# A change to a kernel

A Trainium2 kernel in raw Bass. Each change is traced through the code before it is run; then its result is given, and at the end why.

## The inputs

From the reference program:

~~~python
D_MODEL = 2048
BATCH = 1
SEQ = 256
DEPTH = 1
HEAD_DIM = 128
N_HEADS = D_MODEL // HEAD_DIM
H_A = N_HEADS // 2
H_B = N_HEADS - H_A
D_A = H_A * HEAD_DIM
D_B = H_B * HEAD_DIM
D_PROJ = 3 * D_A + 3 * D_B + H_B
DILATED_PATTERNS = ((128, 1), (512, 4), (2048, 16))
NUM_BUCKETS = 32
MAX_DISTANCE = 2048
FOX_BLOCK = 128
D_FF = ((8 * D_MODEL // 3 + 127) // 128) * 128
RMS_EPS = 1e-6
NEG_INF = -1e30
ATTN_SCALE = HEAD_DIM ** -0.5
kernel_name = "hybrid_dilated_fox_macaron"
_drawn_inputs = setup_inputs
def setup_inputs(seed: int = 0) -> dict:
    key = jax.random.key(seed)
    ks = jax.random.split(key, 17)
    f32 = jnp.float32
    def gain(k, shape):
        return (1.0 + 0.02 * jax.random.normal(k, shape)).astype(f32)
    x = jax.random.normal(ks[0], (BATCH, SEQ, D_MODEL), f32)
    ffn1_norm = gain(ks[1], (DEPTH, D_MODEL))
    ffn1_w_in = jax.random.normal(ks[2], (DEPTH, D_MODEL, 2 * D_FF), f32) * D_MODEL ** -0.5
    ffn1_w_out = jax.random.normal(ks[3], (DEPTH, D_FF, D_MODEL), f32) * D_FF ** -0.5
    mix_norm = gain(ks[4], (DEPTH, D_MODEL))
    w_in = jax.random.normal(ks[5], (DEPTH, D_MODEL, D_PROJ), f32) * D_MODEL ** -0.5
    q_norm_a = gain(ks[6], (DEPTH, HEAD_DIM))
    k_norm_a = gain(ks[7], (DEPTH, HEAD_DIM))
    q_norm_b = gain(ks[8], (DEPTH, HEAD_DIM))
    k_norm_b = gain(ks[9], (DEPTH, HEAD_DIM))
    forget_bias = (jnp.linspace(1.0, 4.0, H_B, dtype=f32)[None, :]
                   + 0.1 * jax.random.normal(ks[10], (DEPTH, H_B), f32))
    rel_bias_table = 0.5 * jax.random.normal(ks[11], (NUM_BUCKETS, H_A), f32)
    w_out = jax.random.normal(ks[12], (DEPTH, D_A + D_B, D_MODEL), f32) * (D_A + D_B) ** -0.5
    ffn2_norm = gain(ks[13], (DEPTH, D_MODEL))
    ffn2_w_in = jax.random.normal(ks[14], (DEPTH, D_MODEL, 2 * D_FF), f32) * D_MODEL ** -0.5
    ffn2_w_out = jax.random.normal(ks[15], (DEPTH, D_FF, D_MODEL), f32) * D_FF ** -0.5
    return {"x": x, "ffn1_norm": ffn1_norm, "ffn1_w_in": ffn1_w_in, "ffn1_w_out": ffn1_w_out,
            "mix_norm": mix_norm, "w_in": w_in, "q_norm_a": q_norm_a, "k_norm_a": k_norm_a,
            "q_norm_b": q_norm_b, "k_norm_b": k_norm_b, "forget_bias": forget_bias,
            "rel_bias_table": rel_bias_table, "w_out": w_out, "ffn2_norm": ffn2_norm,
            "ffn2_w_in": ffn2_w_in, "ffn2_w_out": ffn2_w_out}
def setup_inputs(seed=0):
    import zlib
    import numpy as np
    out = dict(_drawn_inputs(seed))
    spreads = {}
    factors = {'ffn1_norm': 6.069,
     'mix_norm': 6.224,
     'q_norm_a': 8.0,
     'k_norm_a': 8.0,
     'q_norm_b': 8.0,
     'k_norm_b': 8.0,
     'ffn2_norm': 7.337}
    for name, (base, spread) in spreads.items():
        noise = np.random.default_rng([zlib.crc32(name.encode()), seed]).standard_normal(out[name].shape)
        drawn = base * np.exp(spread * noise) if base else spread * noise
        out[name] = __import__('jax').numpy.asarray(drawn.astype(out[name].dtype))
    for name, factor in factors.items():
        out[name] = (out[name] * factor).astype(out[name].dtype)
    return out
~~~

## The kernel

This version passes the check below. Parts that the changes do not touch are left out, as marked.

~~~python
import math
from contextlib import ExitStack
import numpy as np
import concourse.bass as bass
from concourse import mybir
P = 128
D_MODEL, SEQ, HEAD_DIM = 2048, 256, 128
D_FF = ((8 * D_MODEL // 3 + 127) // 128) * 128
KT = D_MODEL // P
FT = D_FF // P
TB = SEQ // P
H_A = H_B = 8
N_HEADS = H_A + H_B
D_A = H_A * HEAD_DIM
EPS = 1e-6
SCALE = HEAD_DIM ** -0.5
MASKED = -1e30
NUM_BUCKETS, MAX_DISTANCE = 32, 2048
PATTERNS = ((128, 1), (512, 4), (2048, 16))
VEC = 384
HALF = KT // 2
OUT_TILES = [min(KT, FT - KT * t) for t in range(3)]
RAW_SLOTS, HALF_SLOTS = 3, 4
UNROLL = 6
FFN_IN = [0, 0]
FFN_OUT = [0, 0]
FFN_OUT[0] = 2 * FT
HEADS = FFN_OUT[0] + 3 * KT
W_OUT = HEADS + 3 * N_HEADS
FFN_IN[1] = W_OUT + KT
FFN_OUT[1] = FFN_IN[1] + 2 * FT
END = FFN_OUT[1] + 3 * KT
B_FFN_IN, B_FFN_OUT = [0, 0], [0, 0]
B_FFN_OUT[0] = 2 * FT
B_HEADS = B_FFN_OUT[0] + KT
B_W_OUT = B_HEADS + 3 * N_HEADS
# ... lines 37 to 39 left out
    def __init__(self, off, reg=None, step=0):
        self.off, self.reg, self.step = off, reg, step
    def __add__(self, k):
        return Count(self.off + k, self.reg, self.step)
    def __sub__(self, k):
        return self + (-k)
    def __mul__(self, k):
        return Count(self.off * k, self.reg, self.step * k)
    def __floordiv__(self, k):
        assert self.step % k == 0
        return Count(self.off // k, self.reg, self.step // k)
    def __mod__(self, k):
        assert self.step % k == 0
        return self.off % k
    def exists(self):
        return self.off >= 0
    def value(self):
        return self.off if self.reg is None or not self.step else self.reg * self.step + self.off
def wait(eng, sem, count):
    if isinstance(count, int):
        count = Count(count)
    assert count.reg is None or count.off >= 0
    if count.reg is None and count.off <= 0:
        return
    eng.wait_ge(sem, count.value())
def cols(index, size):
    return bass.ds((index * size).value(), size)
def layer(nc, io, out):
    f32, f32r = mybir.dt.float32, mybir.dt.float32r
    ALU, ACT, AX = mybir.AluOpType, mybir.ActivationFunctionType, mybir.AxisListType
    ctx = ExitStack()
    with ctx:
        base = -(-nc.sbuf_base // 64) * 64
        place = [base]
        def sb(name, shape, dtype=f32):
            size = -(-int(np.prod(shape[1:])) * 4 // 32) * 32
            t = nc.alloc_sbuf_tensor_at(name, shape, dtype, offset=place[0])
            place[0] += size
            return t
# ... lines 79 to 81 left out
        raw = sb("raw", [P, RAW_SLOTS, KT, P])
        whi = sb("whi", [P, HALF_SLOTS, HALF, P], f32r)
        wlo = sb("wlo", [P, HALF_SLOTS, HALF, P], f32r)
        main = sb("main", [P, 2, SEQ])
        total = sb("total", [P, 2, SEQ])
# ... lines 87 to 142 left out
        def ps(name):
            return ctx.enter_context(nc.psum_tensor(name, [P, 512], f32))
# ... lines 145 to 149 left out
        scratch = nc.dram_tensor("bias_vectors", (H_A, P, VEC), f32).ap()
        def sem(name):
            return ctx.enter_context(nc.semaphore(name))
        raw_full = [sem(f"raw_full{s}") for s in range(RAW_SLOTS)]
        weights_hi, weights_lo, weights_used = sem("weights_hi"), sem("weights_lo"), sem("weights_used")
        main_copied, block_summed = sem("main_copied"), sem("block_summed")
        gate_scaled, silu_done, up_scaled, act_done, act_hi, act_ready = (
# ... lines 157 to 179 left out
        vN_psum, vN_ready, logit_psum, logit_ready, max_ready, nmax_ready, exp_ready = (
            sem(n) for n in ("vN_psum", "vN_ready", "logit_psum", "logit_ready", "max_ready", "nmax_ready", "exp_ready"))
        den_ready, rden_ready, prob_ready, probT_psum, probT_ready, o_psum, mix_hi, mix_ready = (
            sem(n) for n in ("den_ready", "rden_ready", "prob_ready", "probT_psum", "probT_ready", "o_psum", "mix_hi", "mix_ready"))
        ost_psum, ost_ready = sem("ost_psum"), sem("ost_ready")
        stored = [sem("stored0"), sem("stored1")]
        def x_tile(j):
            return xT[:, cols(j, SEQ)]
        def x_split(j, part):
            return xs[:, bass.ds(j.value(), 1), part, :].rearrange("p a s -> p (a s)")
        def d_tile(head, lo, hi):
            at = (head // 2 + (H_A if head % 2 else 0)) * (3 * P)
            return dmat[:, bass.ds((at + lo).value(), hi - lo)]
        def mix_tile(head, part):
            at = head // 2 + (H_A if head % 2 else 0)
            return mix[:, bass.ds(at.value(), 1), part, :].rearrange("p a s -> p (a s)")
        def half_tiles(h_in_block):
            t, half = h_in_block // 2, h_in_block % 2
            return min(HALF, OUT_TILES[t] - HALF * half)
        block = ctx.enter_context(nc.Block())
        @block.sync
        def _(sp):
            def piece(n, src, tiles=KT):
                wait(sp, weights_lo, (n - RAW_SLOTS + 1) * 2)
                sp.dma_start(raw[:, n % RAW_SLOTS, 0:tiles, :], src).then_inc(raw_full[n % RAW_SLOTS], 16)
            sp.dma_start(gain_rows[:], io["ffn1_norm"][0].rearrange("(k p) -> k p", p=P)).then_inc(gains_loaded, 16)
            x_rows = io["x"][0].rearrange("(b p) d -> p b d", p=P)
# ... lines 207 to 212 left out
                def in_piece(q, n):
                    c = (q // 2) * P + (D_FF if q % 2 else 0)
                    piece(n, w_in[:, :, bass.ds(c.value(), P)])
# ... lines 216 to 238 left out
        def _(pool):
# ... lines 240 to 255 left out
            def add_square(X, j0):
                wait(pool, x_squared, X + 1)
                if j0:
                    wait(pool, xms_psum, X.off // KT)
                    pool.tensor_copy(ssq[:], xsq[:, X % 2, :]).then_inc(ssq_added, 1)
                else:
                    wait(pool, ssq_added, X)
                    pool.tensor_tensor(ssq[:], ssq[:], xsq[:, X % 2, :], ALU.add).then_inc(ssq_added, 1)
            def x_power(s):
                wait(pool, xms_ready, s + 1)
                pool.tensor_tensor(xrs[:], xms[:], neg_half[:], ALU.pow).then_inc(xrs_ready, 1)
# ... lines 267 to 270 left out
            for s in (1, 2):
                first = KT * (s - 1)
                add_square(Count(first), True)
                add_square(Count(first + 1), False)
                with pool.Fori(0, KT // 2 - 1) as i:
                    for j in range(2):
                        add_square(Count(first + 2 + j, i, 2), False)
                if s == 1:
                    pool.wait_ge(weights_used, 2 * HEADS)
                    pool.wait_ge(vec_stored, 16)
                    pool.dma_start(mult[:], io["c_mult"]).then_inc(mixer_loaded, 16)
# ... lines 282 to 290 left out
        def _(pe):
            mm = nc.tensor.matmul
            def pair(bank, slot, kk, moving, first, last, m=P):
                mm(bank[:, 0:2 * SEQ], whi[:, slot, kk, :], moving.rearrange("p a s -> p (a s)"), start=first, stop=False,
                   skip_group_check=True)
                return mm(bank[:, SEQ:2 * SEQ], wlo[:, slot, kk, :], moving[:, 0, :], start=False, stop=last,
                          skip_group_check=True)
            def half(h, bank, tiles, k0, k_total, moving, before=None):
                wait(pe, weights_lo, h + 1)
                for kk in range(tiles):
                    k = k0 + kk
                    if before:
                        before(k)
                    last = pair(bank, h % HALF_SLOTS, kk, moving[:, k, :, :], k == 0, k == k_total - 1)
                last.then_inc(weights_used, 1)
            def in_block(n, b, moving, before=None, between=None):
                wait(pe, block_summed, b - 1)
                half(n * 2, acc[b % 2], HALF, 0, KT, moving, before)
                if between:
                    between()
                half(n * 2 + 1, acc[b % 2], HALF, HALF, KT, moving, before)
            def out_block(n, b, before=None):
                wait(pe, block_summed, b - 1)
                for h in range(6):
                    half(n * 2 + h, acc[b % 2], half_tiles(h), HALF * h, FT, act, before)
            def x_stats(s):
                wait(pe, ssq_added, KT * s)
                for b in range(TB):
                    last = mm(ps_st[:, b:b + 1], ssq[:, b * P:(b + 1) * P], inv_d[:], start=True, stop=True)
                last.then_inc(xms_psum, 1)
            def x_spread(s):
                wait(pe, xrs_ready, s + 1)
                for b in range(TB):
                    last = mm(ps_bc[:, b * P:(b + 1) * P], xrs[:, b:b + 1].to_broadcast([P, P]), ident[:],
                              start=True, stop=True, skip_group_check=True)
                last.then_inc(rstd_psum, 1)
            pe.wait_ge(gains_loaded, 16)
# ... lines 328 to 336 left out
            def small_products():
                pe.wait_ge(gains2_loaded, 6 * 16)
                pe.wait_ge(gains_ready, 1)
                rows = 2 * KT + 4
                nc.tensor.transpose(ps_st[:, 0:rows], gain_rows2[:], ident[0:rows, 0:rows]).then_inc(gains_psum, 1)
                pe.wait_ge(vec_loaded, 48)
                mm(ps_o[0:H_A, 0:VEC], table[:], one_hot[:], start=True, stop=True).then_inc(vec_psum, 1)
            def ffn_in(u, before, s):
                n, b = FFN_IN[u], B_FFN_IN[u]
                in_block(Count(n), Count(b), xs, before)
                if u:
                    x_stats(s)
                in_block(Count(n + 1), Count(b + 1), xs, between=lambda: x_spread(s))
                with pe.Fori(0, (2 * FT - 2) // UNROLL) as i:
                    for q in range(2, 2 + UNROLL):
                        in_block(Count(n + q, i, UNROLL), Count(b + q, i, UNROLL), xs)
            def tile_ready(first):
                return lambda k: wait(pe, x_ready, first + k + 1)
            small_products()
            ffn_in(0, tile_ready(0), 0)
# ... lines 357 to 361 left out
            def head_stats(H):
                if not H.exists():
                    return
                wait(pe, squared_ready, H * 2 + 2)
                mm(ps_st[:], inv_hr[:].to_broadcast([P, P]), hsq_hi[:, H % 2, :], start=True, stop=False)
                mm(ps_st[:], inv_hr[:].to_broadcast([P, P]), hsq_lo[:, H % 2, :], start=False, stop=True).then_inc(hms_psum, 1)
            def v_turn(H):
                if not H.exists():
                    return
                wait(pe, v_ready, H + 1)
                wait(pe, vN_ready, H)
                for b in range(TB):
                    last = nc.tensor.transpose(ps_v[:, b * P:(b + 1) * P], vT[:, b * P:(b + 1) * P], ident[:])
                last.then_inc(vN_psum, 1)
            def logits(H):
                if not H.exists():
                    return
                wait(pe, qn_ready, H + 1)
                wait(pe, kn_ready, H + 1)
                mm(ps_l[:, 0:P], qn[:, 0:P], kn[:, 0:P], start=True, stop=True, skip_group_check=True)
                mm(ps_l[:, P:3 * P], qn[:, P:2 * P], kn[:], start=True, stop=True,
                   skip_group_check=True).then_inc(logit_psum, 1)
            def prob_turn(H):
                if not H.exists():
                    return
                wait(pe, prob_ready, H + 1)
                for c in range(3):
                    last = nc.tensor.transpose(ps_pt[:, c * P:(c + 1) * P], pnorm[:, c * P:(c + 1) * P], ident[:])
                last.then_inc(probT_psum, 1)
            def weighted(H):
                if not H.exists():
                    return
                wait(pe, probT_ready, H + 1)
                wait(pe, vN_ready, H + 1)
                wait(pe, mix_ready, H)
                mm(ps_o[:, 0:SEQ], vN[:, H % 2, 0, :], probT[:, 0:SEQ], start=True, stop=False, skip_group_check=True)
                mm(ps_o[:, P:SEQ], vN[:, H % 2, 1, :], probT[:, SEQ:3 * P], start=False, stop=True,
                   skip_group_check=True).then_inc(o_psum, 1)
            def forget_product():
                pe.wait_ge(wf_ready, 1)
                for k in range(KT):
                    mm(ps_l[0:H_B, 0:2 * SEQ], wf_hi[:, k, :], xs[:, k, :, :].rearrange("p a s -> p (a s)"),
                       start=k == 0, stop=False, skip_group_check=True)
                    last = mm(ps_l[0:H_B, SEQ:2 * SEQ], wf_lo[:, k, :], xs[:, k, 0, :], start=False, stop=k == KT - 1,
                              skip_group_check=True)
                last.then_inc(f_psum, 1)
            def forget_turn():
                pe.wait_ge(nlf_ready, 1)
                for b in range(TB):
                    last = nc.tensor.transpose(ps_v[:, b * H_B:(b + 1) * H_B], f_tot[:, b * P:(b + 1) * P], ident[0:H_B, 0:H_B])
                last.then_inc(nlfT_psum, 1)
            def forget_sums():
                pe.wait_ge(nlfT_ready, 1)
                pe.wait_ge(mixer_loaded, 5 * 16)
                mm(ps_st[:, 0:H_B], upper[:, 0, 0:P], nlfT[:, 0, :], start=True, stop=True, skip_group_check=True)
                mm(ps_st[:, H_B:2 * H_B], upper[:, 0, P:SEQ], nlfT[:, 0, :], start=True, stop=False, skip_group_check=True)
                mm(ps_st[:, H_B:2 * H_B], upper[:, 1, P:SEQ], nlfT[:, 1, :], start=False, stop=True,
                   skip_group_check=True).then_inc(ncum_psum, 1)
                for h in range(H_B):
                    bank = row_banks[h % 2]
                    wait(pe, d_built, h - 1)
                    mm(bank[:, 0:SEQ], nlfT[:, 0, h:h + 1].to_broadcast([P, P]), upper[:, 0, :], start=True, stop=False,
                       skip_group_check=True)
                    mm(bank[:, P:SEQ], nlfT[:, 1, h:h + 1].to_broadcast([P, P]), upper[:, 1, P:SEQ], start=False, stop=True,
                       skip_group_check=True).then_inc(row_psum, 1)
            def head(n, b, H, before=None, forget=False):
                def stats_at(k):
                    if before:
                        before(k)
                    if k == 2:
                        head_stats(H - 1)
                in_block(n, b, xs, stats_at)
                if forget:
                    x_stats(1)
                    forget_product()
                    x_spread(1)
                in_block(n + 1, b + 1, xs)
                if forget:
                    forget_turn()
                v_turn(H - 1)
                prob_turn(H - 2)
                in_block(n + 2, b + 2, xs)
                if forget:
                    forget_sums()
                logits(H - 1)
                weighted(H - 2)
            for H in range(4):
                head(Count(HEADS + 3 * H), Count(B_HEADS + 3 * H), Count(H), tile_ready(KT) if H == 0 else None, H == 0)
            with pe.Fori(0, N_HEADS // 2 - 2) as i:
                for g in range(2):
                    head(Count(HEADS + 12 + 3 * g, i, 6), Count(B_HEADS + 12 + 3 * g, i, 6), Count(4 + g, i, 2))
            last_head = N_HEADS - 1
            def part(j, tiles, first=False):
                h0 = 2 * (W_OUT + j)
                for k in tiles:
                    if first and k == tiles[0]:
                        wait(pe, block_summed, B_W_OUT + j - 1)
                        wait(pe, weights_lo, h0 + 2)
                    done = pair(acc[(B_W_OUT + j) % 2], (h0 + k // HALF) % HALF_SLOTS, k % HALF, mix[:, k, :, :],
                                first and k == tiles[0], k == KT - 1)
                    if k in (HALF - 1, KT - 1):
                        done.then_inc(weights_used, 1)
            pe.wait_ge(mix_ready, last_head - 3)
            part(0, [0, 1], True)
            head_stats(Count(last_head))
            part(0, [2, 3, 4, 5, 8, 9, 10, 11, 12, 13])
            pe.wait_ge(mix_ready, last_head - 1)
            part(0, [6, 14])
            v_turn(Count(last_head))
            prob_turn(Count(last_head - 1))
            part(1, [0, 1, 2, 3, 4, 5, 6], True)
            weighted(Count(last_head - 1))
            part(1, [8, 9, 10])
            logits(Count(last_head))
            part(1, [11, 12, 13, 14])
            prob_turn(Count(last_head))
            weighted(Count(last_head))
            pe.wait_ge(mix_ready, last_head + 1)
            part(0, [7, 15])
            part(1, [7, 15])
            for j in range(2, 4):
                in_block(Count(W_OUT + j), Count(B_W_OUT + j), mix)
            with pe.Fori(0, (KT - 4) // UNROLL) as i:
                for q in range(4, 4 + UNROLL):
                    in_block(Count(W_OUT + q, i, UNROLL), Count(B_W_OUT + q, i, UNROLL), mix)
            def out_turn(j):
                wait(pe, x_updated, j + 3 * KT + 1)
                wait(pe, ost_ready, j - 1)
                for b in range(TB):
                    last = nc.tensor.transpose(o_banks[j % 2][:, b * P:(b + 1) * P],
                                               x_final[:, j % 2, b * P:(b + 1) * P], ident[:])
                last.then_inc(ost_psum, 1)
            ffn_in(1, tile_ready(2 * KT), 2)
            out_block(Count(FFN_OUT[1]), Count(B_FFN_OUT[1]), lambda k: wait(pe, act_ready, FT + k + 1))
            out_block(Count(FFN_OUT[1] + 3), Count(B_FFN_OUT[1] + 1))
            out_turn(Count(0))
            with pe.Fori(0, KT // 2 - 1) as i:
                for j in range(2):
                    out_block(Count(FFN_OUT[1] + 6 + 3 * j, i, 6), Count(B_FFN_OUT[1] + 2 + j, i, 2))
                    out_turn(Count(1 + j, i, 2))
            out_turn(Count(KT - 1))
        @block.scalar
        def _(act_e):
            A = nc.scalar.activation
            def split(h, tiles=HALF):
                n = h // 2
                slot, first = n % RAW_SLOTS, HALF * (h % 2)
                wait(act_e, raw_full[slot], (n // RAW_SLOTS + 1) * 16)
                wait(act_e, weights_used, h - HALF_SLOTS + 1)
                A(whi[:, h % HALF_SLOTS, 0:tiles, :], raw[:, slot, first:first + tiles, :], ACT.Copy).then_inc(weights_hi, 1)
            def copy_main(b, used):
                wait(act_e, weights_used, used)
                A(main[:, b % 2, :], acc[b % 2][:, 0:SEQ], ACT.Copy).then_inc(main_copied, 1)
            def x_split_hi(X, j):
                wait(act_e, x_updated, X + 1)
                A(x_split(j, 0), x_tile(j), ACT.Copy, scale=gains[:, bass.ds(X.value(), 1)]).then_inc(x_hi, 1)
            def x_square_free(X):
                wait(act_e, ssq_added, X - (KT + 1))
            def x_square(X, j):
                A(xsq[:, X % 2, :], x_tile(j), ACT.Square).then_inc(x_squared, 1)
            def copy_rstd(s):
                wait(act_e, rstd_psum, s + 1)
                A(rstd[:], ps_bc[:, 0:SEQ], ACT.Copy).then_inc(rstd_ready, 1)
            act_e.wait_ge(small_set, 2)
            A(xss4[:, 0, 0:1], inv_h[:], ACT.Square).then_inc(table_warm, 1)
            act_e.wait_ge(table_warm, 1)
            act_e.wait_ge(gains_ready, 1)
            for j in range(KT):
                x_split_hi(Count(j), Count(j))
                if j in (6, 11):
                    split(Count(j // 7))
                if j >= KT // 2:
                    c, b = (j - KT // 2) // TB, j % TB
                    w = D_MODEL // 4
                    act_e.wait_ge(x_loaded[c], 16)
                    A(x_in_sq[:, c, b, :], x_in[:, b, c * w:(c + 1) * w], ACT.Square, accum_out=xss4[:, b, c:c + 1]).then_inc(xss4_ready, 1)
            split(Count(2))
            split(Count(3))
            act_e.wait_ge(f_loaded, 32)
            A(wf_hi[:], wf[:], ACT.Copy).then_inc(wf_hi_ready, 1)
            A(inv_hr[:], inv_h[:], ACT.Copy).then_inc(inv_hr_ready, 1)
            def hidden_early(u, p):
                copy_main(p + B_FFN_IN[u], (p + FFN_IN[u] + 1) * 2)
            def hidden_late(u, p, is_up):
                F = p // 2 + u * FT
                if is_up:
                    wait(act_e, act_done, F + 1)
                    A(act[:, bass.ds((p // 2).value(), 1), 0, :].rearrange("p a s -> p (a s)"), act_f[:], ACT.Copy).then_inc(act_hi, 1)
                else:
                    wait(act_e, gate_scaled, F + 1)
                    A(silu[:], gate[:], ACT.Silu).then_inc(silu_done, 1)
            def out_late(u, j):
                if u == 0:
                    x_square_free(j + KT)
                    x_split_hi(j + KT, j)
                    x_square(j + KT, j)
                else:
                    store(j - 1)
            def store(j):
                if not j.exists():
                    return
                wait(act_e, ost_psum, j + 1)
                wait(act_e, stored[j % 2], (j // 2) * 16)
                A(ost[:, j % 2, :, :], o_banks[j % 2][:, 0:SEQ].rearrange("p (b d) -> p b d", b=TB), ACT.Copy).then_inc(ost_ready, 1)
                wait(act_e, ost_ready, j + 1)
                act_e.dma_start(out[0].rearrange("(b p) d -> p b d", p=P)[:, :, cols(j, P)], ost[:, j % 2, :, :]).then_inc(stored[j % 2], 16)
            def swiglu(u):
                copy_rstd(2 * u)
                with act_e.Fori(0, (2 * FT - 2) // UNROLL) as i:
                    for q in range(2, 2 + UNROLL):
# ... lines 572 to 587 left out
                        out_late(u, Count(0))
                with act_e.Fori(0, KT // 2 - 1) as i:
                    for q in range(UNROLL, 2 * UNROLL):
                        n = Count(FFN_OUT[u] + q, i, UNROLL)
                        j = Count((q - 4) // 3, i, 2)
                        split(n * 2, half_tiles(q % 3 * 2))
                        if q % 3 == 1:
                            copy_main(j + B_FFN_OUT[u], (j * 3 + (FFN_OUT[u] + 3)) * 2)
                        split(n * 2 + 1, half_tiles(q % 3 * 2 + 1))
                        if q % 3 == 1:
                            out_late(u, j)
            def last_out(u):
                copy_main(Count(B_FFN_OUT[u] + KT - 1), Count(FFN_OUT[u] + 3 * KT) * 2)
            swiglu(0)
            def exps(H):
                if not H.exists():
                    return
                wait(act_e, nmax_ready, H + 1)
                for b in range(TB):
                    c = slice(b * P, b * P + (b + 1) * P)
                    last = A(prob[:, c], prob[:, c], ACT.Exp, bias=nmx[:, b:b + 1],
                             **({"accum_out": den[:, b:b + 1]} if H % 2 else {}))
                last.then_inc(exp_ready, 1)
            def copy_vN(H):
                if H.exists():
                    wait(act_e, vN_psum, H + 1)
                    A(vN[:, H % 2, :, :], ps_v[:, 0:SEQ].rearrange("p (b d) -> p b d", b=TB), ACT.Copy).then_inc(vN_ready, 1)
            def copy_probT(H):
                if H.exists():
                    wait(act_e, probT_psum, H + 1)
                    A(probT[:], ps_pt[:, 0:3 * P], ACT.Copy).then_inc(probT_ready, 1)
            def mix_split_hi(H):
                if H.exists():
                    wait(act_e, o_psum, H + 1)
                    A(mix_tile(H, 0), ps_o[:, 0:SEQ], ACT.Copy).then_inc(mix_hi, 1)
            def head_rstd(H):
                if H.exists():
                    wait(act_e, hms_ready, H + 1)
                    A(hrs[:], hms[:], ACT.Ln, scale=-2.0).then_inc(hlog_ready, 1)
                    wait(act_e, hlog_ready, H + 1)
                    A(hrs[:], hrs[:], ACT.Exp, scale=-0.5).then_inc(hrs_guessed, 1)
            def square_hi(H, c):
                wait(act_e, squared, H * 2 + (c + 1))
                A(hsq_hi[:, H % 2, c * SEQ:(c + 1) * SEQ], hsq[:, c, :], ACT.Copy).then_inc(squared_hi, 1)
            def head_slots(H, forget=False):
                n, b = H * 3 + (HEADS + 2), H * 3 + B_HEADS
                used = H * 6 + 2 * (HEADS + 1)
                split(n * 2)
                copy_main(b, used)
                if forget:
                    wait(act_e, f_psum, 1)
                    A(f_main, ps_l[0:H_B, 0:SEQ], ACT.Copy).then_inc(f_copied, 1)
                    copy_rstd(1)
                head_rstd(H - 1)
                split(n * 2 + 1)
                square_hi(H, 0)
                if forget:
                    wait(act_e, f_step, 4)
                    A(f_exp, f_main, ACT.Exp).then_inc(f_exped, 1)
                    wait(act_e, f_exped, 1)
                    A(f_exp, f_exp, ACT.Ln, bias=1.0).then_inc(f_exped, 1)
                split((n + 1) * 2)
                copy_main(b + 1, used + 2)
                if forget:
                    wait(act_e, nlfT_psum, 1)
                    A(nlfT[:], ps_v[:, 0:TB * H_B].rearrange("p (b h) -> p b h", b=TB), ACT.Copy).then_inc(nlfT_ready, 1)
                copy_vN(H - 1)
                copy_probT(H - 2)
                split((n + 1) * 2 + 1)
                square_hi(H, 1)
                split((n + 2) * 2)
                copy_main(b + 2, used + 4)
                mix_split_hi(H - 2)
                split((n + 2) * 2 + 1)
                exps(H - 1)
            split(Count(2 * HEADS))
            split(Count(2 * HEADS + 1))
            split(Count(2 * HEADS + 2))
            last_out(0)
            split(Count(2 * HEADS + 3))
            out_late(0, Count(KT - 1))
            for H in range(4):
                head_slots(Count(H), H == 0)
            with act_e.Fori(0, N_HEADS // 2 - 2) as i:
                for g in range(2):
                    head_slots(Count(4 + g, i, 2))
            last_head = N_HEADS - 1
            head_rstd(Count(last_head))
            copy_vN(Count(last_head))
            copy_probT(Count(last_head - 1))
            exps(Count(last_head))
            mix_split_hi(Count(last_head - 1))
            copy_probT(Count(last_head))
            mix_split_hi(Count(last_head))
            def mixed_slot(n, j):
                split(n * 2)
                copy_main(j + B_W_OUT, (j + (W_OUT + 1)) * 2)
                split(n * 2 + 1)
                x_square_free(j + 2 * KT)
                x_split_hi(j + 2 * KT, j)
                x_square(j + 2 * KT, j)
            for j in range(2):
                mixed_slot(Count(W_OUT + 2 + j), Count(j))
            with act_e.Fori(0, (KT - 4) // UNROLL) as i:
                for q in range(UNROLL):
                    mixed_slot(Count(W_OUT + 4 + q, i, UNROLL), Count(2 + q, i, UNROLL))
            for j in range(2):
                mixed_slot(Count(FFN_IN[1] + j), Count(KT - 2 + j))
            swiglu(1)
            last_out(1)
            store(Count(KT - 2))
            store(Count(KT - 1))
            for s in range(2):
                act_e.wait_ge(stored[s], 16 * KT // 2)
        @block.vector
        def _(dve):
            V = nc.vector
            def split(h, tiles=HALF):
                n = h // 2
                slot, first = n % RAW_SLOTS, HALF * (h % 2)
                wait(dve, weights_hi, h + 1)
                V.tensor_tensor(wlo[:, h % HALF_SLOTS, 0:tiles, :], raw[:, slot, first:first + tiles, :],
                                whi[:, h % HALF_SLOTS, 0:tiles, :].bitcast(f32), ALU.subtract).then_inc(weights_lo, 1)
            def add_halves(b):
                wait(dve, main_copied, b + 1)
                V.tensor_tensor(total[:, b % 2, :], main[:, b % 2, :], acc[b % 2][:, SEQ:2 * SEQ], ALU.add).then_inc(block_summed, 1)
            def scaled(b, dest, done):
                wait(dve, block_summed, b + 1)
                V.tensor_tensor(dest, total[:, b % 2, :], rstd[:], ALU.mult).then_inc(done, 1)
            def x_split_lo(X, j):
                wait(dve, x_hi, X + 1)
                wait(dve, x_updated, X + 1)
                V.scalar_tensor_tensor(x_split(j, 1), x_tile(j), gains[:, bass.ds(X.value(), 1)],
                                       x_split(j, 0).bitcast(f32), ALU.mult, ALU.subtract).then_inc(x_ready, 1)
            def x_mean_square(s):
                wait(dve, xms_psum, s)
                V.tensor_scalar(xms[:], ps_st[:, 0:TB], EPS, None, ALU.add).then_inc(xms_ready, 1)
            dve.wait_ge(gains_psum, 1)
            V.tensor_copy(gains[:, 0:KT], ps_st[:, 0:KT]).then_inc(gains_ready, 1)
            dve.wait_ge(gains_ready, 1)
            for j in range(KT + 1):
                if j < KT:
                    dve.wait_ge(x_psum, j + 1)
                    V.tensor_copy(x_tile(Count(j)), x_banks[j % 4][:, 0:SEQ]).then_inc(x_updated, 1)
                if j > 0:
                    x_split_lo(Count(j - 1), Count(j - 1))
                if j in (7, 12):
                    split(Count(j // 8))
            dve.wait_ge(xss4_ready, 8)
            V.reduce_sum(xss[:], xss4[:], AX.X).then_inc(xss_ready, 1)
            dve.wait_ge(xss_ready, 1)
            V.tensor_scalar(xms[:], xss[:], 1.0 / D_MODEL, EPS, ALU.mult, ALU.add).then_inc(xms_ready, 1)
            split(Count(2))
            split(Count(3))
            dve.wait_ge(gains_psum, 2)
            V.tensor_copy(gains[:, KT:3 * KT + 4], ps_st[:, 0:2 * KT + 4]).then_inc(gains_ready, 1)
            dve.wait_ge(gains_ready, 2)
            for g in range(2):
                q = 3 * KT + 2 * g
                V.scalar_tensor_tensor(gqk[:, g:g + 1], gains[:, q:q + 1], SCALE, gains[:, q + 1:q + 2],
                                       ALU.mult, ALU.mult).then_inc(gqk_ready, 1)
            dve.wait_ge(vec_psum, 1)
            V.tensor_tensor(vec[:], ps_o[0:H_A, 0:VEC], vec_mask[:], ALU.add).then_inc(vec_ready, 1)
            dve.wait_ge(wf_hi_ready, 1)
            V.tensor_tensor(wf_lo[:], wf[:], wf_hi[:].bitcast(f32), ALU.subtract).then_inc(wf_ready, 1)
            def hidden_early(u, p, is_up):
                b, F = p + B_FFN_IN[u], p // 2 + u * FT
                add_halves(b)
                if is_up:
                    scaled(b, up[:], up_scaled)
                    wait(dve, up_scaled, F + 1)
                    wait(dve, silu_done, F + 1)
                    V.tensor_tensor(act_f[:], silu[:], up[:], ALU.mult).then_inc(act_done, 1)
                else:
                    wait(dve, rstd_ready, 2 * u + 1)
                    scaled(b, gate[:], gate_scaled)
            def hidden_late(u, p, is_up):
                if not is_up:
                    return
                F, f = p // 2 + u * FT, p // 2
                wait(dve, act_done, F + 1)
                wait(dve, act_hi, F + 1)
                hi = act[:, bass.ds(f.value(), 1), 0, :].rearrange("p a s -> p (a s)")
                lo = act[:, bass.ds(f.value(), 1), 1, :].rearrange("p a s -> p (a s)")
                V.tensor_tensor(lo, act_f[:], hi.bitcast(f32), ALU.subtract).then_inc(act_ready, 1)
            def add_to_x(b, j, factor, dest=None):
                wait(dve, block_summed, b + 1)
                V.scalar_tensor_tensor(x_tile(j) if dest is None else dest, total[:, b % 2, :], factor, x_tile(j),
                                       ALU.mult, ALU.add).then_inc(x_updated, 1)
            def out_early(u, j):
                b = j + B_FFN_OUT[u]
                add_halves(b)
                add_to_x(b, j, 0.5, x_final[:, j % 2, :] if u else None)
            def out_late(u, j):
                if u == 0:
                    x_split_lo(j + KT, j)
# ... lines 784 to 816 left out
            def square(H, c, source):
                wait(dve, q_ready if c == 0 else k_ready, H + 1)
                V.tensor_tensor(hsq[:, c, :], source, source, ALU.mult).then_inc(squared, 1)
            def square_lo(H, c):
                wait(dve, squared_hi, H * 2 + (c + 1))
                V.tensor_tensor(hsq_lo[:, H % 2, c * SEQ:(c + 1) * SEQ], hsq[:, c, :],
                                hsq_hi[:, H % 2, c * SEQ:(c + 1) * SEQ].bitcast(f32), ALU.subtract).then_inc(squared_ready, 1)
            def head_mean_square(H):
                if H.exists():
                    wait(dve, hms_psum, H + 1)
                    V.tensor_scalar(hms[:], ps_st[:], EPS, -0.5, ALU.add, ALU.mult).then_inc(hms_ready, 1)
            def correct_head_rstd(H):
                if not H.exists():
                    return
                wait(dve, hrs_guessed, H + 1)
                V.tensor_tensor(hcorr[:], hrs[:], hrs[:], ALU.mult).then_inc(hcorr_step, 1)
                wait(dve, hcorr_step, H * 2 + 1)
                V.tensor_tensor(hcorr[:], hcorr[:], hms[:], ALU.mult).then_inc(hcorr_step, 1)
                wait(dve, hcorr_step, H * 2 + 2)
                V.scalar_tensor_tensor(hrs[:], hcorr[:], 1.5, hrs[:], ALU.add, ALU.mult).then_inc(hrs_ready, 1)
            def norm_qk(H):
                if H.exists():
                    wait(dve, hrs_ready, H + 1)
                    V.tensor_tensor(qn[:], qT[:, H % 2, :], hrs[:, 0:SEQ], ALU.mult).then_inc(qn_ready, 1)
                    V.scalar_tensor_tensor(kn[:], kT[:], gqk[:, H % 2:H % 2 + 1], hrs[:, SEQ:2 * SEQ],
                                           ALU.mult, ALU.mult).then_inc(kn_ready, 1)
            def softmax_max(H):
                if not H.exists():
                    return
                wait(dve, logit_psum, H + 1)
                V.tensor_tensor(prob[:], ps_l[:, 0:3 * P], d_tile(H, 0, 3 * P), ALU.add).then_inc(logit_ready, 1)
                wait(dve, logit_ready, H + 1)
                for b in range(TB):
                    last = V.reduce_max(mx[:, b:b + 1], prob[:, b * P:b * P + (b + 1) * P], AX.X)
                last.then_inc(max_ready, 1)
                wait(dve, max_ready, H + 1)
                V.tensor_scalar(nmx[:], mx[:], -1.0, None, ALU.mult).then_inc(nmax_ready, 1)
            def softmax_norm(H):
                if not H.exists():
                    return
                wait(dve, exp_ready, H + 1)
                if H % 2 == 0:
                    for b in range(TB):
                        c = slice(b * P, b * P + (b + 1) * P)
                        last = V.scalar_tensor_tensor(prob[:, c], prob[:, c], 1.0, mult[:, c], ALU.mult, ALU.mult,
                                                      accum_out=den[:, b:b + 1])
                    last.then_inc(den_ready, 1)
                    wait(dve, den_ready, H // 2 + 1)
                V.reciprocal(rden[:], den[:]).then_inc(rden_ready, 1)
                wait(dve, rden_ready, H + 1)
                for b in range(TB):
                    c = slice(b * P, b * P + (b + 1) * P)
                    last = V.tensor_scalar(pnorm[:, c], prob[:, c], rden[:, b:b + 1], None, ALU.mult)
                last.then_inc(prob_ready, 1)
            def mix_split_lo(H):
                if H.exists():
                    wait(dve, mix_hi, H + 1)
                    V.tensor_tensor(mix_tile(H, 1), ps_o[:, 0:SEQ], mix_tile(H, 0).bitcast(f32), ALU.subtract).then_inc(mix_ready, 1)
            def forget_gate():
                wait(dve, f_copied, 1)
                V.tensor_tensor(f_tot, f_main, ps_l[0:H_B, SEQ:2 * SEQ], ALU.add).then_inc(f_step, 1)
                wait(dve, f_step, 1)
                V.tensor_tensor(f_tot, f_tot, rstd[0:H_B, :], ALU.mult).then_inc(f_step, 1)
                wait(dve, f_step, 2)
                V.tensor_scalar(f_tot, f_tot, f_bias[:], None, ALU.add).then_inc(f_step, 1)
                wait(dve, f_step, 3)
                V.scalar_tensor_tensor(f_main, f_tot, -1.0, f_tot, ALU.mult, ALU.min).then_inc(f_step, 1)
                wait(dve, f_step, 4)
                V.tensor_scalar(f_tot, f_tot, -1.0, 0.0, ALU.mult, ALU.max).then_inc(f_step, 1)
            def forget_bias_tiles():
                wait(dve, ncum_psum, 1)
                V.tensor_copy(ncum[:], ps_st[:, 0:TB * H_B].rearrange("p (b h) -> p b h", b=TB)).then_inc(ncum_ready, 1)
                wait(dve, ncum_ready, 1)
                dve.wait_ge(mixer_loaded, 5 * 16)
                for h in range(H_B):
                    wait(dve, row_psum, h + 1)
                    for b in range(TB):
                        lo, hi = b * P, b * P + (b + 1) * P
                        last = V.scalar_tensor_tensor(d_tile(Count(2 * h + 1), lo, hi), row_banks[h % 2][:, 0:(b + 1) * P],
                                                      ncum[:, b, h:h + 1], causal[:, lo:hi], ALU.subtract, ALU.add)
                    last.then_inc(d_built, 1)
                wait(dve, d_built, H_B)
            def head_slots(H, forget=False):
                n, b = H * 3 + (HEADS + 2), H * 3 + B_HEADS
                split(n * 2)
                if forget:
                    x_mean_square(1)
                add_halves(b)
                if forget:
                    wait(dve, rstd_ready, 2)
                scaled(b, qT[:, H % 2, :], q_ready)
                square(H, 0, qT[:, H % 2, :])
                if forget:
                    forget_gate()
                correct_head_rstd(H - 1)
                norm_qk(H - 1)
                split(n * 2 + 1)
                if forget:
                    wait(dve, f_step, 5)
                    wait(dve, f_exped, 2)
                    V.tensor_tensor(f_tot, f_tot, f_exp, ALU.add).then_inc(nlf_ready, 1)
                square_lo(H, 0)
                split((n + 1) * 2)
                add_halves(b + 1)
                wait(dve, kn_ready, H)
                scaled(b + 1, kT[:], k_ready)
                square(H, 1, kT[:])
                split((n + 1) * 2 + 1)
                square_lo(H, 1)
                split((n + 2) * 2)
                add_halves(b + 2)
                scaled(b + 2, vT[:], v_ready)
                if forget:
                    forget_bias_tiles()
                softmax_max(H - 1)
                mix_split_lo(H - 2)
                split((n + 2) * 2 + 1)
                head_mean_square(H)
                softmax_norm(H - 1)
            split(Count(2 * HEADS))
            split(Count(2 * HEADS + 1))
            split(Count(2 * HEADS + 2))
            out_early(0, Count(KT - 1))
            split(Count(2 * HEADS + 3))
            out_late(0, Count(KT - 1))
            for H in range(4):
                head_slots(Count(H), H == 0)
            with dve.Fori(0, N_HEADS // 2 - 2) as i:
                for g in range(2):
                    head_slots(Count(4 + g, i, 2))
            last_head = N_HEADS - 1
            correct_head_rstd(Count(last_head))
            norm_qk(Count(last_head))
            softmax_max(Count(last_head))
            mix_split_lo(Count(last_head - 1))
            softmax_norm(Count(last_head))
            mix_split_lo(Count(last_head))
            def mixed_slot(n, j):
                b = j + B_W_OUT
                split(n * 2)
                add_halves(b)
                add_to_x(b, j, 1.0)
                split(n * 2 + 1)
                x_split_lo(j + 2 * KT, j)
            for j in range(2):
                mixed_slot(Count(W_OUT + 2 + j), Count(j))
            with dve.Fori(0, (KT - 4) // UNROLL) as i:
                for q in range(UNROLL):
                    mixed_slot(Count(W_OUT + 4 + q, i, UNROLL), Count(2 + q, i, UNROLL))
            for j in range(2):
                mixed_slot(Count(FFN_IN[1] + j), Count(KT - 2 + j))
            swiglu(1)
            out_early(1, Count(KT - 1))
def buckets():
    d = np.arange(SEQ, dtype=np.float32)
    exact = NUM_BUCKETS // 2
    large = exact + (np.log(np.maximum(d, np.float32(1)) / np.float32(exact)) / np.float32(math.log(MAX_DISTANCE / exact))
                     * np.float32(NUM_BUCKETS - exact)).astype(np.int32)
    return np.where(np.arange(SEQ) < exact, np.arange(SEQ), np.minimum(large, NUM_BUCKETS - 1))
def constants():
    dist = np.arange(SEQ)
    count = sum(((dist % d == 0) & (dist <= w)).astype(np.float32) for w, d in PATTERNS)
    one_hot = np.zeros((NUM_BUCKETS, VEC), np.float32)
    vec_mask = np.full((H_A, VEC), MASKED, np.float32)
    for d, bucket in enumerate(buckets()):
        if count[d]:
            one_hot[bucket, SEQ - 1 - d] = 1
            vec_mask[:, SEQ - 1 - d] = 0
    p = np.arange(P)[:, None]
    delta = np.concatenate([p - np.arange(P)[None], P + p - np.arange(SEQ)[None]], axis=1)
    c_mult = np.where(delta >= 0, count[np.maximum(delta, 0)], 0).astype(np.float32)
    c_causal = np.where(delta >= 0, 0, MASKED).astype(np.float32)
    j = np.arange(TB)[None, :, None] * P + np.arange(P)[:, None, None]
    c_upper = (j <= np.arange(SEQ)[None, None, :]).astype(np.float32)
    return {"c_one_hot": one_hot, "c_vec_mask": vec_mask, "c_mult": c_mult, "c_causal": c_causal, "c_upper": c_upper}
def kernel(**inputs):
    import concourse.bacc as bacc
    from concourse.bass_utils import run_bass_kernel_spmd
    nc = bacc.Bacc("TRN2", target_bir_lowering=False, num_devices=1)
    arrays = {name: np.ascontiguousarray(a) for name, a in {**inputs, **constants()}.items()}
    io = {name: nc.dram_tensor(name, a.shape, mybir.dt.from_np(a.dtype), kind="ExternalInput").ap() for name, a in arrays.items()}
    out = nc.dram_tensor("out", (1, SEQ, D_MODEL), mybir.dt.float32, kind="ExternalOutput").ap()
    layer(nc, io, out)
    result = run_bass_kernel_spmd(nc, [arrays], core_ids=[0])
    return result.results[0]["out"]
~~~

## The check

Each version is built for the chip and then run in the instruction-level simulator with its race detector on. The run must end, and the outputs must be finite and agree with the reference within bounds. A version can fail by a data race, a semaphore race, a deadlock, NaN or inf, wrong values, a read of memory that it has not written, or a refusal by the build. The simulator fills memory that was never written with NaN and refuses most reads of bytes that still belong to an earlier tile.

## Change 1, to the kernel above

~~~diff
--- before.py
+++ after.py
@@ -451,7 +451,7 @@
                 for g in range(2):
                     head(Count(HEADS + 12 + 3 * g, i, 6), Count(B_HEADS + 12 + 3 * g, i, 6), Count(4 + g, i, 2))
             last_head = N_HEADS - 1
-            def part(j, tiles, first=False):
+            def part(j, tiles, first=False, used=0):
                 h0 = 2 * (W_OUT + j)
                 for k in tiles:
                     if first and k == tiles[0]:
@@ -459,26 +459,29 @@
                         wait(pe, weights_lo, h0 + 2)
                     done = pair(acc[(B_W_OUT + j) % 2], (h0 + k // HALF) % HALF_SLOTS, k % HALF, mix[:, k, :, :],
                                 first and k == tiles[0], k == KT - 1)
-                    if k in (HALF - 1, KT - 1):
-                        done.then_inc(weights_used, 1)
+                if used:
+                    done.then_inc(weights_used, used)
             pe.wait_ge(mix_ready, last_head - 3)
             part(0, [0, 1], True)
             head_stats(Count(last_head))
             part(0, [2, 3, 4, 5, 8, 9, 10, 11, 12, 13])
+            v_turn(Count(last_head))
             pe.wait_ge(mix_ready, last_head - 1)
             part(0, [6, 14])
-            v_turn(Count(last_head))
+            part(1, [0, 1, 2, 3, 4, 5, 6], True)
             prob_turn(Count(last_head - 1))
-            part(1, [0, 1, 2, 3, 4, 5, 6], True)
+            part(1, [8, 9])
             weighted(Count(last_head - 1))
-            part(1, [8, 9, 10])
             logits(Count(last_head))
-            part(1, [11, 12, 13, 14])
+            part(1, [10, 11, 12, 13, 14])
+            pe.wait_ge(mix_ready, last_head)
+            part(0, [7], used=1)
+            part(1, [7])
             prob_turn(Count(last_head))
             weighted(Count(last_head))
             pe.wait_ge(mix_ready, last_head + 1)
-            part(0, [7, 15])
-            part(1, [7, 15])
+            part(0, [15], used=2)
+            part(1, [15], used=1)
             for j in range(2, 4):
                 in_block(Count(W_OUT + j), Count(B_W_OUT + j), mix)
             with pe.Fori(0, (KT - 4) // UNROLL) as i:
@@ -675,8 +678,8 @@
             head_rstd(Count(last_head))
             copy_vN(Count(last_head))
             copy_probT(Count(last_head - 1))
+            mix_split_hi(Count(last_head - 1))
             exps(Count(last_head))
-            mix_split_hi(Count(last_head - 1))
             copy_probT(Count(last_head))
             mix_split_hi(Count(last_head))
             def mixed_slot(n, j):
@@ -947,8 +950,8 @@
             last_head = N_HEADS - 1
             correct_head_rstd(Count(last_head))
             norm_qk(Count(last_head))
+            mix_split_lo(Count(last_head - 1))
             softmax_max(Count(last_head))
-            mix_split_lo(Count(last_head - 1))
             softmax_norm(Count(last_head))
             mix_split_lo(Count(last_head))
             def mixed_slot(n, j):
~~~

### Trace

1. Hunks in diff order.
 - `part` gains `used=0`. The rule `if k in (HALF - 1, KT - 1): done.then_inc(weights_used, 1)` becomes one `then_inc(weights_used, used)` after the loop, on `weights_used`.
 - PE tail: `v_turn(15)` moves before the `mix_ready` 14 wait (`ps_v`, `vT`). `part(1,[0..6],True)` moves before `prob_turn(14)` (`acc[1]`, `ps_pt`). The later part 1 tiles are regrouped as [8,9] and [10..14]. A new `mix_ready` 15 wait lets tile 7 be used early in both parts. Tile 15 comes last with increments 2 and 1.
 - Scalar: `mix_split_hi(14)` moves before `exps(15)`.
 - Vector: `mix_split_lo(14)` moves before `softmax_max(15)`.

2. Numbers: KT=16, FT=43, HEADS=134, W_OUT=182, B_HEADS=102, B_W_OUT=150. Part 0 uses halves 364 and 365 in slots 0 and 1; part 1 uses 366 and 367 in slots 2 and 3. Part 0 accumulates in `acc[0]`, part 1 in `acc[1]`. Every half through 363 is counted before the tail, so `weights_used` is 364 on entry.

3. Do the counts still end right? `part(0,[7],used=1)` gives 365, `part(1,[7])` adds nothing, `part(0,[15],used=2)` gives 367, `part(1,[15],used=1)` gives 368. The old four increments also ended at 368, so the later waits of `mixed_slot` and the loops keep their base.

4. Does any value release a slot too early? `split(368)` needs 365 and overwrites slot 0, which holds part 0 tiles 0 to 7. The last of these is tile 7, which carries the increment. `split(369)` needs 366 and overwrites slot 1; 366 is first met at 367, on tile 15 of part 0. `split(370)` needs 367 and slot 2; part 1 tile 7 was issued before part 0 tile 15, and the Trainium skill's TensorE page says matmuls complete in program order. `split(371)` needs 368, on the last tile. Each release follows its last reader.

5. Does `copy_main` see finished sums? Block 150 waits (0+183)*2 = 366, met at 367 after tile 15 in `acc[0]`. Block 151 waits 368, after tile 15 in `acc[1]`. All increments of `weights_used` come from the PE in order, so no wait can be met by an unordered one. The jump from 365 to 367 skips only the exact value 366, and the wait is `wait_ge`.

6. Is an increment of 2 on a matmul legal? `done` is the returned second `mm` of `pair`, and `then_inc` takes a value argument, used with 16 on DMAs. The Trainium skill's overview says compute semaphores increment by 1. Whether the builder enforces that as a limit is not shown; hang arithmetic works with 2. This stays an open build risk.

7. Tile coverage. Part 0: 0,1 | 2-5,8-13 | 6,14 | 7 | 15. Part 1: 0-6 | 8,9 | 10-14 | 7 | 15. Each has all sixteen once, `start` on k=0 and `stop` on k=15 last. The start matmul covers all 512 columns of its bank, and the groups sit in different banks, so the written bits of one do not affect the other.

8. Are the mix tiles ready? `mix_tile` sends head 12 to 6, 13 to 14, 14 to 7, 15 to 15. `mix_ready` 12 covers 0-5 and 8-13; 14 covers 6 and 14; the new wait `last_head` = 15 covers head 14, tile 7. Tile 15 follows the wait for 16. Part 1 reads tile 6 and tile 14 only after the wait for 14. Nothing is read early.

9. `v_turn(15)` earlier: it waits `v_ready` 16 and `vN_ready` 15. The first comes from Vector `scaled(b + 2, vT[:], v_ready)` in head slot 15; the second from `copy_vN(14)` there, and that copy also frees `ps_v`. Could `copy_vN(15)` overwrite `vN[:,1]` while `weighted(13)` reads it? `weighted(13)` is issued in `head(15)`, before this transpose, so `vN_psum` 16 implies it has completed. The former `mix_ready` 14 wait was not needed for that.

10. `part(1,[0..6],True)` earlier: it waits `block_summed` 150 (block 149, v of head 15) and `weights_lo` 368. Vector's `split(367)` stands before `softmax_norm(14)`, and Scalar's before `exps(14)`, so neither needs `prob_turn(14)`. No cycle arises.

11. `prob_turn(14)` overwrites `ps_pt`: `weighted(13)`, earlier on the PE, waited `probT_ready` 14, so `copy_probT(13)` is done. `copy_probT(14)` overwrites `probT` after `probT_psum` 15, hence after `weighted(13)`. `prob_turn(15)` still follows `weighted(14)`, which waits `probT_ready` 15. For `pnorm`, `softmax_norm(15)` depends through `exp_ready`, `nmax_ready` and `logit_psum` 16 on `logits(15)`, issued after `prob_turn(14)`.

12. Deadlock walk.
 - PE `head_stats(15)` feeds Vector `head_mean_square(15)`, Scalar `head_rstd(15)`, then Vector correction and `norm_qk(15)`.
 - Scalar next takes `copy_vN(15)` (PE `v_turn` done), `copy_probT(14)` (after PE `prob_turn(14)`, fed by `softmax_norm(14)`), and `mix_split_hi(14)`, needing `o_psum` 15.
 - PE `weighted(14)` needs `probT_ready` 15, `vN_ready` 15, `mix_ready` 14, all from earlier items.
 - Vector `mix_split_lo(14)` needs `mix_hi` 15 only. PE `logits(15)` needs `kn_ready` 16, given before Vector blocks there.
 - Vector then runs `softmax_max(15)`, Scalar `exps(15)`, Vector `softmax_norm(15)`, PE `prob_turn(15)`, Scalar `copy_probT(15)`, PE `weighted(15)`.
 - The PE's new wait for `mix_ready` 15 stands after `logits(15)` and needs only `mix_split_lo(14)`. The chain advances throughout.

13. Other overlaps on the moved Scalar and Vector work. `mix_split_hi(14)` reads `ps_o` after `o_psum` 15; `mix_split_lo(14)` waits `mix_hi` 15, so the two engines do not share the bank at once. `weighted(15)` waits `mix_ready` 15 before rewriting `ps_o`. `softmax_max(15)` writes `prob` and reads `ps_l`, neither touched by the mix splits. `logits(15)` rewrites `ps_l` after `kn_ready` 16, which follows `softmax_max(14)`'s own `logit_ready` wait. The left-out bank aliases (lines 145 to 149) cannot be checked, though the banks touched in the tail are the same set.

14. Weighing: counts, slots, banks and the wait chain all close. The riskiest new access is `copy_vN(15)` into `vN[:,1]` after the early `v_turn(15)`; it is closed by `wait(act_e, vN_psum, H + 1)` with in-order PE completion. The remaining doubt is a builder refusal of the increment of 2. The forecast is a pass.

Verdict before the run: it passes the check (chance of passing: 86 in 100).

### Result

The version passed the check.

## Why change 1 passed

A near version failed with a data race:

~~~text
RaceCondition: Single-core race (core 0)
READ(whi_52) without proper synchronization with prior op WRITE(whi_52) which is Activation instruction #816, but this READ is only synchronized with Activation instructions through #813.
Prior Instruction I-4281 : ACT Activation wait:S[weights_used]>=366 out=[dt.float32r@whi_52_set+1024:[[4096, 128], [1, 1024]]] in=[dt.float32@raw_51_set+3072:[[6144, 128], [1, 1024]], 0, 1, 0] func=ActivationFunctionType.Copy  update:S[weights_hi]++1
[cut]
~~~

From that version to this one:

~~~diff
--- before.py
+++ after.py
@@ -452,5 +452,5 @@
                     head(Count(HEADS + 12 + 3 * g, i, 6), Count(B_HEADS + 12 + 3 * g, i, 6), Count(4 + g, i, 2))
             last_head = N_HEADS - 1
-            def part(j, tiles, first=False):
+            def part(j, tiles, first=False, used=0):
                 h0 = 2 * (W_OUT + j)
                 for k in tiles:
@@ -460,6 +460,6 @@
                     done = pair(acc[(B_W_OUT + j) % 2], (h0 + k // HALF) % HALF_SLOTS, k % HALF, mix[:, k, :, :],
                                 first and k == tiles[0], k == KT - 1)
-                    if k in (HALF - 1, KT - 1):
-                        done.then_inc(weights_used, 1)
+                if used:
+                    done.then_inc(weights_used, used)
             pe.wait_ge(mix_ready, last_head - 3)
             part(0, [0, 1], True)
@@ -476,11 +476,11 @@
             part(1, [10, 11, 12, 13, 14])
             pe.wait_ge(mix_ready, last_head)
-            part(0, [7])
+            part(0, [7], used=1)
             part(1, [7])
             prob_turn(Count(last_head))
             weighted(Count(last_head))
             pe.wait_ge(mix_ready, last_head + 1)
-            part(0, [15])
-            part(1, [15])
+            part(0, [15], used=2)
+            part(1, [15], used=1)
             for j in range(2, 4):
                 in_block(Count(W_OUT + j), Count(B_W_OUT + j), mix)
~~~

The easiest place to break was the release of weight slots. Tile 7 of both parts now runs before tile 15 of either, while `split` trusts `weights_used` as a count of halves finished in order. With the old rule `if k in (HALF - 1, KT - 1)`, as in the near version, `part(0, [7])` raises it from 364 to 365 and `part(1, [7])` to 366. That meets `wait(act_e, weights_used, h - HALF_SLOTS + 1)` for half 369, whose slot 369 % 4 = 1 still holds half 365, needed for tile 15 of part 0.

The message shows this: `wait:S[weights_used]>=366`, output at `whi_52_set+1024`, which is slot 1 at 8*128 elements per slot, input at `raw_51_set+3072`. The unsynchronized read is likely `part(0, [15])`; the message does not name it. `copy_main` of block 150 also waits 366, so it could likewise read `acc[0]` early in that version (not run to a message).

Here `part(0, [7], used=1)` gives 365 and `part(1, [7])` adds nothing. `part(0, [15], used=2)` gives 367 and `part(1, [15], used=1)` gives 368. Value 366 is met only after tile 15 of part 0. Half 366, finished earlier, is counted there too, since matmuls complete in program order by the Trainium skill's TensorE page. The deciding rule is the code's own wait arithmetic.

The trace in hindsight. The forecast was right. Steps 3 to 5 decided it: 365, 367, 368, with 366 first met after tile 15 of part 0. They cover the slots and `copy_main`, which are the places the near version opened. Step 14 ranks `copy_vN(15)` as the riskiest access, while the near run failed at the slot release that step 4 had closed. Step 6 left the increment of 2 open: the build and simulator accept it, though the skill overview says compute semaphores increment by 1; on a chip it is not run. Step 13 rested on left-out bank aliases, and the pass shows no simulated race there.

To carry over. When matmuls of several weight halves are interleaved under one counting semaphore, replay each value against the slot whose overwrite it permits and the bank whose read it permits, and give an increment only once every half up to that count has had its last reader.
